# A change to a kernel

A Trainium2 kernel in Tile. Each change is traced through the code before it is run; then its result is given, and at the end why.

## The inputs

From the reference program:

~~~python
D_MODEL = 1024
BATCH = 1
SEQ = 512
DEPTH = 2
HEAD_DIM = 64
GRID_W = 64
ROPE_THETA = 10000.0
NORM_EPS = 1e-6
NEG_INF = -1e30
A_Q_HEADS = 8
A_KV_HEADS = 2
A_RADIUS = 128
B_PAIRS = ((128, 1), (512, 4), (2048, 16))
B_HEADS_PER_GROUP = 2
B_HEADS = B_HEADS_PER_GROUP * len(B_PAIRS)
C_HEADS = 4
C_QK_DIM = 32
C_V_DIM = 2 * C_QK_DIM
C_Q_BLOCK = 128
D_HEADS = 4
NA_ROWS = 8
NA_COLS = 16
D_MLP = 4 * D_MODEL
N_BRANCHES = 4
A_Q_COLS = A_Q_HEADS * HEAD_DIM
A_KV_COLS = A_KV_HEADS * HEAD_DIM
B_COLS = B_HEADS * HEAD_DIM
C_QK_COLS = C_HEADS * 2 * C_QK_DIM
C_V_COLS = C_HEADS * C_V_DIM
D_COLS = D_HEADS * HEAD_DIM
GATE_COLS = N_BRANCHES * D_MODEL
IN_SPLITS = (A_Q_COLS, A_KV_COLS, A_KV_COLS, B_COLS, B_COLS, B_COLS,
             C_QK_COLS, C_QK_COLS, C_V_COLS, D_COLS, D_COLS, D_COLS, GATE_COLS)
IN_COLS = sum(IN_SPLITS)
A_OUT = A_Q_HEADS * HEAD_DIM
B_OUT = B_HEADS_PER_GROUP * HEAD_DIM
C_OUT = C_HEADS * C_V_DIM
D_OUT = D_HEADS * HEAD_DIM
def setup_inputs(seed: int = 0) -> dict:
    key = jax.random.key(seed)
    ks = jax.random.split(key, 19)
    f32 = jnp.float32
    nrm = lambda kk, shape, sc: jax.random.normal(kk, shape, f32) * sc
    gain = lambda kk, shape: 1.0 + 0.02 * jax.random.normal(kk, shape, f32)
    return {
        "x": nrm(ks[0], (BATCH, SEQ, D_MODEL), 1.0),
        "attn_norm_g": gain(ks[1], (DEPTH, D_MODEL)),
        "w_in": nrm(ks[2], (DEPTH, D_MODEL, IN_COLS), D_MODEL ** -0.5),
        "a_qk_norm_g": gain(ks[3], (DEPTH, 2, HEAD_DIM)),
        "a_sink": nrm(ks[4], (DEPTH, A_Q_HEADS), 0.5),
        "b_qk_norm_g": gain(ks[5], (DEPTH, 2, HEAD_DIM)),
        "c_qk_norm_g": gain(ks[6], (DEPTH, 2, C_QK_DIM)),
        "c_lambda": nrm(ks[7], (DEPTH, 4, C_QK_DIM), 0.1),
        "c_subln_g": gain(ks[8], (DEPTH, C_V_DIM)),
        "d_qk_norm_g": gain(ks[9], (DEPTH, 2, HEAD_DIM)),
        "d_rel_bias": nrm(ks[10], (DEPTH, D_HEADS, 2 * NA_ROWS - 1, 2 * NA_COLS - 1), 0.1),
        "w_branch_a": nrm(ks[11], (DEPTH, A_OUT, D_MODEL), A_OUT ** -0.5),
        "w_branch_b": nrm(ks[12], (DEPTH, B_OUT, D_MODEL), B_OUT ** -0.5),
        "w_branch_c": nrm(ks[13], (DEPTH, C_OUT, D_MODEL), C_OUT ** -0.5),
        "w_branch_d": nrm(ks[14], (DEPTH, D_OUT, D_MODEL), D_OUT ** -0.5),
        "w_out": nrm(ks[15], (DEPTH, D_MODEL, D_MODEL), D_MODEL ** -0.5),
        "mlp_norm_g": gain(ks[16], (DEPTH, D_MODEL)),
        "w_up": nrm(ks[17], (DEPTH, D_MODEL, D_MLP), D_MODEL ** -0.5),
        "w_down": nrm(ks[18], (DEPTH, D_MLP, D_MODEL), D_MLP ** -0.5),
    }
def setup_inputs(seed=0):
    import zlib
    import numpy as np
    out = dict(_drawn_inputs(seed))
    spreads = {}
    factors = {'attn_norm_g': 2.954,
     'a_qk_norm_g': 8.0,
     'a_sink': 8.0,
     'b_qk_norm_g': 8.0,
     'c_qk_norm_g': 4.511,
     'c_subln_g': 5.106,
     'd_qk_norm_g': 8.0,
     'd_rel_bias': 6.527}
    for name, (base, spread) in spreads.items():
        noise = np.random.default_rng([zlib.crc32(name.encode()), seed]).standard_normal(out[name].shape)
        drawn = base * np.exp(spread * noise) if base else spread * noise
        out[name] = __import__('jax').numpy.asarray(drawn.astype(out[name].dtype))
    for name, factor in factors.items():
        out[name] = (out[name] * factor).astype(out[name].dtype)
    return out
~~~

## The kernel

This version passes the check below. Parts that the changes do not touch are left out, as marked.

~~~python
import math
from contextlib import ExitStack
import numpy as np
import concourse.bass as bass
import concourse.tile as tile
from concourse import mybir
from concourse.masks import make_identity
F32 = mybir.dt.float32
F32R = mybir.dt.float32r
I32 = mybir.dt.int32
AF = mybir.ActivationFunctionType
ALU = mybir.AluOpType
AX = mybir.AxisListType
PSUM = bass.MemoryType.PSUM
DRAM = bass.MemoryType.DRAM
P = 128
S = 512
NT = S // P
D = 1024
KD = D // P
DEPTH = 2
MLP = 4096
EPS = 1e-6
BIG = 1e30
TOP = 3.0e38
RSQRT_MAGIC = float(0x5F3759DF)
A_Q, A_K, A_V = 0, 512, 640
B_Q, B_K, B_V = 768, 1152, 1536
C_Q, C_K, C_V = 1920, 2176, 2432
D_Q, D_K, D_V = 2688, 2944, 3200
GATES = 3456
class Weights:
    def __init__(self):
        self.units = []
        self.size = 0
    def add(self, layer, name, k0, kk, segs):
        n = sum(w for _, w in segs)
        off = self.size
        self.units.append((off, layer, name, k0, kk, tuple(segs), n))
        self.size += P * kk * n
        return off, n
    def pack(self, mats):
        flat = np.empty(self.size, np.float32)
        for off, layer, name, k0, kk, segs, n in self.units:
            rows = mats[name][layer][k0 * P:(k0 + kk) * P].reshape(kk, P, -1)
            dst = flat[off:off + P * kk * n].reshape(P, kk, n)
            c = 0
            for s, w in segs:
                dst[:, :, c:c + w] = rows[:, :, s:s + w].transpose(1, 0, 2)
                c += w
        return flat
TOTAL_W = DEPTH * (D * 7552 + (512 + 128 + 256 + 256) * D + D * D + 2 * D * MLP)
NSTACK, NV, NPROB, NPT, NYS = 6, 3, 9, 5, 13
NQK = 4
CHAIN = 9.0
NPOOL = 5
NQS = 2
EVAC = 'act'
NLO, NHI, NRAW = 4, 4, 3
NLEFT, NRIGHT, NSPLIT = 3, 6, 2
BACKLOG = 1.0
STREAM = "D0 gD1 D1 A0 A1 gD2 zD2 gD0 zD0 zD1 B0 B1 B2 gA0 zA0 gA2 C0 zA2 gA1 zA1 C1 gB1 zB1 gC1 gB2 gB0 zB0 zB2 gC0 zC1 zC0 gC2 zC2"
class Job:
    def __init__(self, left):
        self.left = left
class Pair:
    def __init__(self, scored, done):
        self.turn, self.left, self.scored, self.done = 0, 2, scored, done
class Plan:
    def __init__(self):
        self.t = {"pe": 0.0, "dve": 0.0, "act": 0.0, "pool": 0.0}
        self.tasks = []
        self.free = {}
    def use(self, engine, us):
        self.t[engine] = max(self.t[engine], self.t["pe"]) + us
    def take(self, what, n=1):
        self.free[what] -= n
        assert self.free[what] >= 0, what
    def give(self, what, n=1):
        self.free[what] += n
    def has(self, what, n=1):
        return lambda: self.free[what] >= n
    def add(self, priority, gen):
        self.tasks.append([priority, len(self.tasks), gen, 0.0])
        self.tasks.sort(key=lambda x: (x[0], x[1]))
    def run(self):
        while self.tasks:
            best, wake = None, None
            for x in self.tasks:
                if callable(x[3]):
                    if x[3]():
                        best = x
                        break
                elif x[3] <= self.t["pe"]:
                    best = x
                    break
                else:
                    wake = x[3] if wake is None else min(wake, x[3])
            if best is None:
                assert wake is not None, "the plan cannot go on"
                self.t["pe"] = wake
                continue
            try:
                got = next(best[2])
            except StopIteration:
                self.tasks.remove(best)
                continue
            if callable(got):
                best[3] = got
            else:
                late = max(0.0, max(self.t["dve"], self.t["act"]) - self.t["pe"])
                best[3] = self.t["pe"] + BACKLOG * late + got if got else 0.0
def size(ap):
    n = 1
    for d in ap.shape[1:]:
        n *= d
    return n
def lambda_init(layer):
    return 0.8 - 0.6 * math.exp(-0.3 * layer)
class Net:
    def __init__(self, ctx, tc, ins, out, depth=DEPTH):
# ... lines 122 to 126 left out
        pool = lambda name, bufs, **kw: ctx.enter_context(tc.tile_pool(name=name, bufs=bufs, **kw))
        self.const = pool("const", 1)
        self.hp = pool("hp", 1)
        self.wp = pool("wp", 1)
        self.mm = pool("mm", 3, space=PSUM)
# ... lines 132 to 134 left out
    def setup(self):
        nc, c, I = self.nc, self.const, self.ins
        self.ident = c.tile([P, P], F32, name="ident")
        make_identity(nc, self.ident)
        self.ident_r = c.tile([P, P], F32R, name="ident_r")
        nc.vector.tensor_copy(self.ident_r, self.ident)
        self.rope64n = c.tile([P, 2, NT, 32], F32, name="rope64n")
        self.rope32n = c.tile([P, 2, NT, 16], F32, name="rope32n")
        nc.sync.dma_start(self.rope64n, I["rope64n"])
        nc.sync.dma_start(self.rope32n, I["rope32n"])
        self.blk = c.tile([P, 2], F32, name="blk")
# ... lines 146 to 148 left out
    def balanced_copy(self, out, in_):
        self.turn ^= 1
        if self.turn:
            self.nc.scalar.copy(out, in_)
        else:
            self.nc.vector.tensor_copy(out, in_)
    def act(self, n):
        self.plan.use("act", 0.06 + n / 1230)
    def dve(self, n, fast=False):
        self.plan.use("dve", 0.07 + n / (1920 if fast else 960))
    def pe(self, n):
        self.plan.t["pe"] += n / 2400
    def split(self, hi, lo, src):
        self.nc.scalar.copy(hi, src)
        self.nc.vector.tensor_tensor(lo, src, hi.bitcast(F32), op=ALU.subtract)
        self.act(size(src))
        self.dve(size(src))
    def transpose(self, out, in_):
        short = in_.dtype == F32R
        self.nc.tensor.transpose(out, in_, self.ident_r if short else self.ident)
        self.pe(128 if short else 256)
    def rsqrt(self, pool, ss, n, scale, tag, eng=None):
        nc = self.nc
        eng = eng or nc.gpsimd
        y = pool.tile([P, n], F32, name=f"rs_y_{tag}", tag=f"rs_y_{tag}")
        v = pool.tile([P, n], F32, name=f"rs_v_{tag}", tag=f"rs_v_{tag}")
        w = pool.tile([P, n], F32, name=f"rs_w_{tag}", tag=f"rs_w_{tag}")
        nc.vector.tensor_scalar(v, ss, scale, EPS, op0=ALU.mult, op1=ALU.add)
        nc.vector.tensor_scalar(y.bitcast(I32), v.bitcast(I32), -0.5, RSQRT_MAGIC, op0=ALU.mult, op1=ALU.add)
        for _ in range(3):
# ... lines 179 to 183 left out
    def unit(self, layer, name, k0, kk, segs):
        nc = self.nc
        off, n = self.W.add(layer, name, k0, kk, segs)
        raw = self.wp.tile([P, kk, n], F32, name="w_raw", tag="w_raw", bufs=NRAW)
        hi = self.wp.tile([P, kk, n], F32R, name="w_hi", tag="w_hi", bufs=NHI)
        lo = self.wp.tile([P, kk, n], F32R, name="w_lo", tag="w_lo", bufs=NLO)
# ... lines 190 to 195 left out
        return hi, lo
    def chunk(self, layer, name, k0, kt, segs, order=None):
        n = sum(w for _, w in segs)
        kk = max(1, min(kt, 768 // n))
        while kt % kk:
            kk -= 1
        got = []
        starts = range(0, kt, kk)
        if order:
            starts = sorted(starts, key=lambda k: max(order.index(k + j) for j in range(kk)))
        for k in starts:
            hi, lo = self.unit(layer, name, k0 + k, kk, segs)
            got += [(k + j, hi[:, j, :], lo[:, j, :]) for j in range(kk)]
        return got
    @staticmethod
    def col_chunks(start, total):
        c, left = start, total
        while left:
            w = 384 if left >= 384 else left
            yield c, w
            c += w
            left -= w
    def mm3(self, ps, st, mv, first, last):
        nc = self.nc
        nc.tensor.matmul(ps, st[0], mv[0], start=first, stop=False)
        nc.tensor.matmul(ps, st[0], mv[1], start=False, stop=False)
        nc.tensor.matmul(ps, st[1], mv[0], start=False, stop=last)
        self.pe(3 * size(mv[0]))
    def tm_steps(self, ps, act, toks, units):
        for i, (k, hi, lo) in enumerate(units):
            self.mm3(ps, (act[0][:, k, toks], act[1][:, k, toks]), (hi, lo), i == 0, i == len(units) - 1)
            if i % 2:
                yield 0
    def fm_steps(self, ps, act, units, c0, toks=slice(0, S)):
        for i, (k, hi, lo) in enumerate(units):
            self.mm3(ps, (hi[:, c0:c0 + P], lo[:, c0:c0 + P]), (act[0][:, k, toks], act[1][:, k, toks]),
                     i == 0, i == len(units) - 1)
            if i % 2:
                yield 0
    def tm_group(self, *args):
        for _ in self.tm_steps(*args):
            pass
    def fm_group(self, *args):
        for _ in self.fm_steps(*args):
            pass
    def squares(self, pool, x, ms):
        junk = pool.tile([P, x.shape[1]], F32, name="norm_sq", tag="norm_sq", bufs=1)
        self.nc.scalar.activation(junk, x, AF.Square, scale=D ** -0.5, accum_out=ms)
    def load_gain(self, pool, gain):
        g = pool.tile([P, D], F32, name="norm_g", tag="norm_g", bufs=1)
        self.nc.sync.dma_start(g, gain.partition_broadcast(P))
        return g
    def norm(self, pool, X, ms, g):
        nc = self.nc
        hi = self.hp.tile([P, KD, S], F32R, name="h_hi", tag="h_hi")
        lo = self.hp.tile([P, KD, S], F32R, name="h_lo", tag="h_lo")
        stt = nc.vector.scalar_tensor_tensor
        for t in range(NT):
            small = lambda name: pool.tile([P, 1], F32, name=name, tag=name, bufs=4)
            v, vh, y, w = small("norm_v"), small("norm_vh"), small("norm_y"), small("norm_w")
            nc.vector.tensor_scalar(v, ms[t][0], EPS, None, op0=ALU.add)
            for part in ms[t][1:]:
                nc.vector.tensor_tensor(v, v, part, op=ALU.add)
            nc.vector.tensor_scalar(y.bitcast(I32), v.bitcast(I32), -0.5, RSQRT_MAGIC, op0=ALU.mult, op1=ALU.add)
            nc.vector.tensor_scalar_mul(vh, v, -0.5)
            for _ in range(3):
                stt(w, y, y, vh, op0=ALU.mult, op1=ALU.mult)
                stt(y, w, 1.5, y, op0=ALU.add, op1=ALU.mult)
            for half in range(2):
                cs = slice(half * S, half * S + S)
                h = pool.tile([P, S], F32, name="norm_h", tag="norm_h", bufs=4)
                stt(h, X[t][:, cs], y, g[:, cs], op0=ALU.mult, op1=ALU.mult)
                ps = self.sps.tile([P, 4, P], F32, name="tp", tag="s")
                for j in range(4):
                    self.transpose(ps[:, j, :], h[:, j * P:(j + 1) * P])
                self.split(hi[:, half * 4:half * 4 + 4, t * P:(t + 1) * P],
                           lo[:, half * 4:half * 4 + 4, t * P:(t + 1) * P], ps)
        return hi, lo
    def load_gains(self, pool, layer):
        nc, I = self.nc, self.ins
        self.gain = {}
        for m, dh in (("a", 64), ("b", 64), ("c", 32), ("d", 64)):
            t = pool.tile([P, 2, dh], F32, name=f"gain_{m}", bufs=1)
# ... lines 279 to 281 left out
        self.sink = pool.tile([P, 8], F32, name="sink", bufs=1)
        nc.sync.dma_start(self.sink, I["a_sink"][layer].partition_broadcast(P))
        self.nsink = pool.tile([P, 8], F32, name="nsink", bufs=1)
        nc.vector.tensor_scalar_mul(self.nsink, self.sink, -1.0)
        lam = pool.tile([P, 4, 32], F32, name="lam", bufs=1)
        nc.sync.dma_start(lam.rearrange("p a d -> p (a d)"),
                          I["c_lambda"][layer].rearrange("a d -> (a d)").partition_broadcast(P))
        pr = pool.tile([P, 2, 32], F32, name="lam_pr", bufs=1)
        nc.vector.tensor_tensor(pr, lam[:, 0:4:2, :], lam[:, 1:4:2, :], op=ALU.mult)
        sm = pool.tile([P, 2], F32, name="lam_sm", bufs=1)
        nc.vector.tensor_reduce(sm, pr, axis=AX.X, op=ALU.add)
        ex = pool.tile([P, 2], F32, name="lam_ex", bufs=1)
        nc.scalar.activation(ex, sm, AF.Exp)
        self.nlam = pool.tile([P, 1], F32, name="nlam", bufs=1)
        nc.vector.tensor_tensor(self.nlam, ex[:, 1:2], ex[:, 0:1], op=ALU.subtract)
        nc.vector.tensor_scalar(self.nlam, self.nlam, -lambda_init(layer), None, op0=ALU.add)
        self.subln = pool.tile([P, 1], F32, name="subln", bufs=1)
        for half in range(2):
# ... lines 300 to 302 left out
    def rope_tables(self, pool, m, cs):
# ... lines 304 to 306 left out
        cg = pool.tile([P, NT, 2, dh], F32, name="cg", tag="cg", bufs=1)
        sg = pool.tile([P, NT, 2, dh], F32, name="sg", tag="sg", bufs=1)
# ... lines 309 to 319 left out
    def flat_gain(self, pool):
        g = self.gain["d"]
        t = pool.tile([P, 2, 64], F32, name="dgain", bufs=1)
        self.nc.vector.tensor_scalar_mul(t[:, 0, :], g[:, 0, :], -(64 ** -0.5))
        self.nc.vector.tensor_copy(t[:, 1, :], g[:, 1, :])
        return t
    def qk_norm(self, pool, ps, t, nq, nk, dh, rope=None, flat=None):
        nc = self.nc
        nh = nq + nk
        n = nh * dh
        hf = dh // 2
        qn = pool.tile([P, nh, dh], F32, name="qk_n", tag="qk_n", bufs=NQK)
        nc.scalar.copy(qn, ps[:, 0:n].rearrange("p (h d) -> p h d", d=dh))
        sq = pool.tile([P, nh, dh], F32, name="qk_sq", tag="qk_sq", bufs=2)
# ... lines 334 to 336 left out
        ss = pool.tile([P, nh], F32, name="qk_ss", tag="qk_ss", bufs=2)
# ... lines 338 to 357 left out
    def halves(self, pool, o, nq, nk, dh):
# ... lines 359 to 361 left out
        if dh == 64:
            b = pool.tile([P, nq + 2 * nk, 2 * dh], F32R, name="qk_s", tag="qk_s", bufs=NQS)
# ... lines 364 to 370 left out
        else:
            b = pool.tile([P, nq + nk, 3 * dh], F32R, name="qk_s", tag="qk_s", bufs=NQS)
# ... lines 373 to 376 left out
        for hi, one, lo, src_hi, src_lo in todo:
# ... lines 378 to 382 left out
    def project(self, pool, layer, job, order, segs, nq, nk, dh, rope=None, flat=None, plain=False, vcols=True):
        nc, plan = self.nc, self.plan
        nh = nq + nk
# ... lines 386 to 395 left out
        job.slots = count
# ... lines 397 to 401 left out
        units = self.chunk(layer, "in", 0, KD, segs)
        stacks = [pool.tile([P, 2, S], F32 if plain else F32R, name="stack", tag="stack", bufs=NSTACK) for _ in range(count)]
        at = {x: stacks[i // 2][0:rows, i % 2, :] for i, x in enumerate(blocks)}
# ... lines 405 to 413 left out
        if vcols:
            vt = pool.tile([P, NT, 4, 64], F32 if plain else F32R, name="v", tag="v", bufs=NV)
# ... lines 416 to 419 left out
        for t in range(NT):
            toks = slice(t * P, (t + 1) * P)
            tm_width = width if order != "col" else n
            ps = self.mm.tile([P, S], F32, name="mm", tag="mm")
# ... lines 424 to 436 left out
        if vcols and order == "col":
            ps = self.mm.tile([P, S], F32, name="mm", tag="mm")
# ... lines 439 to 442 left out
    def turn_heads(self, job, stacks, os, t, blocks, rows, order):
        yield CHAIN
        for s, st in enumerate(stacks):
            tp = self.sps.tile([P, 2, 2, P], os[0].dtype, name="tp", tag="s")
# ... lines 447 to 466 left out
    def evacuate(self, out, in_):
        if EVAC == "act" or EVAC == "bal" and self.plan.t["act"] <= self.plan.t["dve"]:
            self.nc.scalar.copy(out, in_)
            self.act(size(in_))
        else:
            self.nc.vector.tensor_copy(out, in_)
            self.dve(size(in_))
    def turn_values(self, pool, job, ps, vt):
        v_t = pool.tile([P, S], F32, name="v_t", tag="pt", bufs=NPT)
        self.nc.scalar.copy(v_t.rearrange("p (b g e) -> p g b e", b=4, e=4), ps.rearrange("p (g b e) -> p g b e", b=4, e=4))
        yield 0.5
        tp = self.sps.tile([P, NT, P], F32, name="tp", tag="s")
        for t in range(NT):
            self.transpose(tp[:, t, :], v_t[:, t * P:(t + 1) * P])
        for v in range(2):
            src = tp.rearrange("p t (h d) -> p t h d", d=64)[:, :, v, :]
            self.split(vt[:, :, 3 * v, :], vt[:, :, 1 + v, :], src)
        job.left -= 1
        yield 0
    def drop_heads(self, job, n=None):
        n = job.slots if n is None else n
        self.plan.give("stack", n)
        job.slots -= n
    def drop_values(self, job):
        self.plan.give("v", job.vslots)
    def scores(self, ps, q, ks, qc, kc):
        for i, k in enumerate(ks):
            self.nc.tensor.matmul(ps, q[:, qc], k[:, kc], start=i == 0, stop=i == len(ks) - 1)
            self.pe(size(ps))
    def values(self, pool, yp, prob_of, blocks, vt, half, first, last):
        nc = self.nc
        mm = nc.tensor.matmul
        queue = []
        def turn(kb, qbs):
            n = len(qbs) * P
            tp = self.sps.tile([P, S], F32, name="tp", tag="s")
            for i, qb in enumerate(qbs):
                self.transpose(tp[:, i * P:(i + 1) * P], prob_of(qb, kb))
            hi = pool.tile([P, S], F32R, name="pt_hi", tag="pt", bufs=NPT)
            lo = pool.tile([P, S], F32R, name="pt_lo", tag="pt", bufs=NPT)
            self.split(hi[:, 0:n], lo[:, 0:n], tp[:, 0:n])
            queue.append((kb, qbs[0] * P, n, hi, lo))
        def product(start, end):
            kb, q0, n, hi, lo = queue.pop(0)
            v = vt[:, kb, 2 * half:2 * half + 2, :].rearrange("p a d -> p (a d)")
            o = yp[:, q0:q0 + n]
            mm(o, v, hi[:, 0:n], start=start, stop=False, skip_group_check=True)
            mm(o, v, lo[:, 0:n], start=False, stop=end, skip_group_check=True)
            self.pe(2 * n)
# ... lines 516 to 521 left out
    def y_tiles(self, pool):
        return (pool.tile([P, S], F32R, name="y_hi", tag="ys", bufs=NYS),
                pool.tile([P, S], F32R, name="y_lo", tag="ys", bufs=NYS))
    def gather(self, pool, yp, y, half):
        here, there = (slice(64 * h, 64 * h + 64) for h in (half, 1 - half))
        rest = pool.tile([P, S], F32, name="y_rest", tag="prob2", bufs=1)
        self.nc.scalar.copy(rest[here, :], yp[there, :])
        self.nc.vector.tensor_tensor(y[here, :], yp[here, :], rest[here, :], op=ALU.add)
        self.act(S)
        self.dve(S)
    def may_store(self, m):
        return lambda: self.plan.free["ys"] >= 2
    def store(self, pool, m, src, back=lambda x: x):
        self.plan.take("ys", 2)
        self.need_y[m] -= 2
        y = self.y_tiles(pool)
        self.split(back(y[0]), back(y[1]), src)
        self.ys[m].append(y)
    def local_head(self, pool, m, pair, jobs, q, k, vt, mask_of, sink, half, back=None):
# ... lines 541 to 545 left out
        negm = pool.tile([P, NT], F32, name="negm", tag="negm", bufs=3)
        den = pool.tile([P, NT], F32, name="den", tag="den", bufs=3)
        probs = []
        for b in range(NT):
            k0, k1 = max(0, b - 1), min(NT, b + 2)
            n = (k1 - k0) * P
            sp = self.sps.tile([P, S], F32, name="s", tag="s")
            self.scores(sp[:, 0:n], q, k, slice(b * P, (b + 1) * P), slice(k0 * P, k1 * P))
            pr = pool.tile([P, S], F32, name="prob", tag="prob", bufs=NPROB)
# ... lines 555 to 567 left out
        if sink is not None:
            es = pool.tile([P, NT], F32, name="es", tag="es", bufs=2)
            nc.scalar.activation(es, negm, AF.Exp, bias=self.sink[:, sink:sink + 1])
            nc.vector.tensor_tensor(den, den, es, op=ALU.add)
        rd = pool.tile([P, NT], F32, name="rden", tag="rden", bufs=3)
        nc.vector.reciprocal(rd, den)
        for b, (pr, k0, n) in enumerate(probs):
# ... lines 575 to 579 left out
        yp = self.yps.tile([P, S], F32, name="y", tag="y")
        if half == 0:
            pair.turn += 0.5
        at = lambda qb, kb: probs[qb][0][:, (kb - probs[qb][1]) * P:(kb - probs[qb][1] + 1) * P]
# ... lines 584 to 586 left out
        if half == 0:
            yield plan.has("prob")
            plan.take("prob")
            pair.y = pool.tile([P, S], F32, name="y_sum", tag="prob", bufs=NPROB)
# ... lines 591 to 601 left out
    def mixer_a(self, pool, layer):
        nc, plan = self.nc, self.plan
        memo = {}
        def rope():
            if "r" not in memo:
                memo["r"] = self.rope_tables(pool, "a", self.rope64n)
            return memo["r"]
        order = [0, 4, 1, 5, 2, 6, 3, 7]
        jobs = [Job(2 + 1), Job(2 + 1)]
        chunks = [
            self.project(pool, layer, jobs[0], "nat", [(A_Q + 64 * h, 64) for h in order[:2]] + [(A_K, 128), (A_V, 128)],
                         2, 2, 64, rope),
            self.project(pool, layer, jobs[1], "nat", [(A_Q + 64 * h, 64) for h in order[2:]], 6, 0, 64, rope, vcols=False),
        ]
        def mask_of():
            if "m" not in memo:
                memo["m"] = pool.tile([P, 384], F32, name="mask_a", tag="mask", bufs=1)
                nc.sync.dma_start(memo["m"], self.ins["mask_a"])
            mask = memo["m"]
            return lambda b, k0: mask[:, (k0 - b + 1) * P:(min(NT, b + 2) - b + 1) * P]
        for p in range(4):
            def scored(p=p):
                self.drop_heads(jobs[1 if p else 0], 1)
                if p == 3:
                    self.drop_heads(jobs[0])
# ... lines 627 to 631 left out
    def mixer_d(self, pool, layer):
        nc, plan, I = self.nc, self.plan, self.ins
        flat = self.flat_gain(pool)
        jobs = [Job(2 + 1), Job(2 + 1)]
        chunks = []
        for p in range(2):
# ... lines 638 to 640 left out
            def mask_of(half, p=p, pair=pair):
                if half == 0:
                    pair.full = pool.tile([P, 2, 896], F32, name="d_full", tag="mask", bufs=1)
                    for h in range(2):
                        nc.sync.dma_start(pair.full[:, h, :], I["mask_d"])
                        plan.take("prob")
                        bias = pool.tile([P, 384], F32, name="d_bias", tag="prob", bufs=NPROB)
# ... lines 648 to 662 left out
        def rope():
            if "r" not in memo:
                memo["r"] = self.rope_tables(pool, "b", self.rope64n)
            return memo["r"]
        jobs = [Job(2 + 1) for _ in range(3)]
        chunks = []
# ... lines 669 to 673 left out
    def dilated(self, pool, jobs):
        nc, plan = self.nc, self.plan
        yield lambda: all(j.left == 0 for j in jobs) and plan.free["prob"] >= 6
        mask = pool.tile([P, 896 + 256], F32, name="mask_b", tag="mask", bufs=1)
# ... lines 678 to 680 left out
        for i in range(2):
# ... lines 682 to 684 left out
            den = pool.tile([P, NT, 2], F32, name="den2", tag="den2", bufs=2)
            dsum = pool.tile([P, NT], F32, name="den", tag="den", bufs=3)
            rd = pool.tile([P, NT], F32, name="rden", tag="rden", bufs=3)
            wide = []
            thin = [pool.tile([P, 2, 2 * P], F32, name="prob_n", tag="prob", bufs=NPROB) for _ in range(2)]
            for c in range(NT):
                cs = slice(c * P, (c + 1) * P)
                sp = self.sps.tile([P, S], F32, name="s", tag="s")
# ... lines 693 to 697 left out
                sq = self.sps.tile([P, S], F32, name="s", tag="s")
# ... lines 699 to 702 left out
                m0 = pool.tile([P, 2], F32, name="negm2", tag="negm2", bufs=4)
                pw = pool.tile([P, S], F32, name="prob", tag="prob", bufs=NPROB)
# ... lines 705 to 727 left out
            yp = self.yps.tile([P, S], F32, name="y", tag="y")
# ... lines 729 to 731 left out
            for g in (1, 2):
                tp = self.sps.tile([P, S], F32, name="tp", tag="s")
                for c in range(NT):
                    self.transpose(tp[:, c * P:(c + 1) * P], thin[c // 2][:, c % 2, (g - 1) * P:g * P])
                pt = pool.tile([P, S], F32, name="pt_p", tag="pt", bufs=NPT)
# ... lines 737 to 748 left out
            if i == 0:
                plan.take("prob")
                y = pool.tile([P, S], F32, name="y_sum", tag="prob", bufs=NPROB)
# ... lines 752 to 762 left out
        def rope():
            if "r" not in memo:
                memo["r"] = self.rope_tables(pool, "c", self.rope32n)
            return memo["r"]
        jobs = [Job(2 + 1) for _ in range(2)]
        chunks = []
# ... lines 769 to 775 left out
    def differential(self, pool, job, pair, i):
# ... lines 777 to 780 left out
        for b in range(NT):
            negm = pool.tile([P, 2], F32, name="negm2", tag="negm2", bufs=4)
            den = pool.tile([P, 2], F32, name="denc", tag="denc", bufs=3)
            sps = [self.sps.tile([P, S], F32, name="s", tag="s") for _ in range(2)]
# ... lines 785 to 787 left out
            for c in range(2):
                nc.vector.tensor_reduce(negm[:, c:c + 1], sps[c], axis=AX.X, op=ALU.min)
                pr = pool.tile([P, S], F32, name="prob", tag="prob", bufs=NPROB) if c == 0 else \
                    pool.tile([P, S], F32, name="prob2", tag="prob2", bufs=1)
# ... lines 792 to 795 left out
            rd = pool.tile([P, 2], F32, name="rdenc", tag="rdenc", bufs=3)
# ... lines 797 to 811 left out
        yp = self.yps.tile([P, S], F32, name="y", tag="y")
# ... lines 813 to 817 left out
        if i == 0:
            plan.take("prob")
            pair.y = pool.tile([P, S], F32, name="y_sum", tag="prob", bufs=NPROB)
# ... lines 821 to 827 left out
        ysq = pool.tile([P, S], F32, name="c_y2", tag="prob2", bufs=1)
# ... lines 829 to 831 left out
        sp = self.sps.tile([P, S], F32, name="s", tag="s")
# ... lines 833 to 835 left out
        ms = pool.tile([P, 2 * NT], F32, name="c_ms", tag="c_ms", bufs=2)
        nc.vector.tensor_copy(ms, sp[:, 0:2 * NT])
        r = self.rsqrt(pool, ms, 2 * NT, 1.0 / 64, "c")
        rb = pool.tile([P, 2 * NT, 64], F32, name="c_rb", tag="prob2", bufs=1)
# ... lines 840 to 842 left out
        tp = self.sps.tile([P, NT, P], F32, name="tp", tag="s")
# ... lines 844 to 849 left out
    def gates(self, pool, layer, m, c0, w):
        nc, plan = self.nc, self.plan
        units = self.chunk(layer, "in", 0, KD, [(GATES + m * D + c0, w)])
        for f in range(0, w, P):
# ... lines 854 to 856 left out
            gp = self.mm.tile([P, S], F32, name="mm", tag="mm")
            yield from self.fm_steps(gp, self.hT, units, f)
            sg = pool.tile([P, S], F32, name="sig", tag="ys", bufs=NYS)
# ... lines 860 to 862 left out
    def branch(self, pool, layer, m, c0, w, merged, turn):
# ... lines 864 to 866 left out
        units = self.chunk(layer, f"branch_{'abcd'[m]}", 0, len(ys), [(c0, w)])
        for f in range(0, w, P):
            ft = (c0 + f) // P
            sg = self.sig[m][c0 + f]
            zp = self.mm.tile([P, S], F32, name="mm", tag="mm")
# ... lines 872 to 887 left out
    def attention(self, layer):
        nc, tc, I, plan = self.nc, self.tc, self.ins, self.plan
        with tc.tile_pool(name=f"attn{layer}", bufs=1) as pool:
            self.load_gains(pool, layer)
            merged = pool.tile([P, KD, S], F32, name="merged")
# ... lines 893 to 916 left out
            def all_of():
                for x in stream:
                    yield from x
            plan.add(5, all_of())
            plan.run()
            hi = self.hp.tile([P, KD, S], F32R, name="m_hi", tag="h_hi")
            lo = self.hp.tile([P, KD, S], F32R, name="m_lo", tag="h_lo")
            for f in self.merges:
                nc.scalar.activation(hi[:, f, :], merged[:, f, :], AF.Copy, scale=0.5)
                nc.vector.scalar_tensor_tensor(lo[:, f, :], merged[:, f, :], 0.5, hi[:, f, :].bitcast(F32),
                                               op0=ALU.mult, op1=ALU.subtract)
        return hi, lo
    def add_rows(self, pool, X, act, layer, name, k0, ms=None, order=None, out=None):
        nc = self.nc
        chunks = list(self.col_chunks(0, D)) if ms is None else [(0, 256), (256, 384), (640, 384)]
        for i, (c0, w) in enumerate(chunks):
            units = self.chunk(layer, name, k0, KD, [(c0, w)], order)
            for t in range(NT):
                ps = self.mm.tile([P, S], F32, name="mm", tag="mm")
                self.tm_group(ps[:, 0:w], act, slice(t * P, (t + 1) * P), units)
                x = X[t][:, c0:c0 + w]
                nc.vector.tensor_tensor(x, x, ps[:, 0:w], op=ALU.add)
                if out is not None:
                    nc.sync.dma_start(out[t * P:(t + 1) * P, c0:c0 + w], x)
                if ms is not None:
                    part = pool.tile([P, 1], F32, name=f"ms{i}", tag=f"ms{i}", bufs=4)
                    self.squares(pool, x, part)
                    ms[t].append(part)
    def up(self, pool, layer, j, u):
        nc = self.nc
        for c0, w in self.col_chunks(0, D):
            units = self.chunk(layer, "up", 0, KD, [(j * D + c0, w)])
            tiles = [self.mm.tile([P, S], F32, name="mm", tag="mm") for _ in range(w // P)] if j == 0 and c0 == 0 else None
            if tiles:
                for ts in (slice(0, S // 2), slice(S // 2, S)):
                    for f in range(w // P):
                        self.fm_group(tiles[f][:, ts], self.hT, units, f * P, ts)
            for f in range(0, w, P):
                ft = (c0 + f) // P
                if tiles:
                    ps = tiles[f // P]
                else:
                    ps = self.mm.tile([P, S], F32, name="mm", tag="mm")
                    self.fm_group(ps, self.hT, units, f)
                r = pool.tile([P, S], F32, name="relu", tag="relu", bufs=2)
                nc.scalar.activation(r, ps, AF.Relu)
                nc.scalar.activation(u[:, ft, :], r, AF.Square)
                yield
    def left_sums(self, pool, x, eng):
        h, kh = S // 2, KD // 2
        x11, x12, x21, x22 = x[:, 0:kh, 0:h], x[:, kh:, 0:h], x[:, 0:kh, h:], x[:, kh:, h:]
        def put(src):
            hi = pool.tile([P, kh, h], F32R, name="l_hi", tag="l_hi", bufs=NLEFT)
            lo = pool.tile([P, kh, h], F32R, name="l_lo", tag="l_lo", bufs=NLEFT)
            self.split(hi, lo, src)
            return hi, lo
        def total(a, b, op):
            s = pool.tile([P, kh, h], F32, name="l_sum", tag="l_sum", bufs=2)
            eng.tensor_tensor(s, a, b, op=op)
            return s
        yield put(x11)
        s1 = total(x21, x22, ALU.subtract)
        yield put(s1)
        s2 = total(s1, x11, ALU.subtract)
        yield put(s2)
        yield put(total(s2, x12, ALU.add))
        yield put(total(x11, x21, ALU.subtract))
        yield put(x12)
        yield put(x22)
    def right_sums(self, pool, layer, name, k0, eng):
        nc = self.nc
        kk, n = 2, D // 2
        def load(kh, nh):
            got = []
            for k in range(k0 + kh * 4, k0 + kh * 4 + 4, kk):
                off, _ = self.W.add(layer, name, k, kk, [(nh * n, n)])
                raw = pool.tile([P, kk, n], F32, name="r_raw", tag="r_raw", bufs=NRIGHT)
                nc.sync.dma_start(raw, self.ins["wflat"][off:off + P * kk * n].rearrange("(p k n) -> p k n", p=P, k=kk))
                got.append(raw)
            return got
        def put(raws):
            got = []
            for raw in raws:
                hi = pool.tile([P, kk, n], F32R, name="r_hi", tag="r_hi", bufs=NSPLIT)
                lo = pool.tile([P, kk, n], F32R, name="r_lo", tag="r_lo", bufs=NSPLIT)
                self.split(hi, lo, raw)
                got += [(hi[:, k, :], lo[:, k, :]) for k in range(kk)]
            return got
        def add(to, of):
            for a, b in zip(to, of):
                eng.tensor_tensor(a, a, b, op=ALU.add)
        w11 = load(0, 0)
        yield put(w11)
        w12 = load(0, 1)
        add(w11, w12)
        yield put(w11)
        w22 = load(1, 1)
        add(w11, w22)
        yield put(w11)
        yield put(w22)
        add(w12, w22)
        yield put(w12)
        w21 = load(1, 0)
        yield put(w21)
        add(w11, w21)
        yield put(w11)
    def add_product(self, pool, X, x, layer, name, k0, alone, ms=None, out=None):
        nc = self.nc
        n = D // 2
        bank = {}
        def onto(t, nh, ps, op, last=False):
            x = X[t][:, nh * n:nh * n + n]
            nc.vector.tensor_tensor(x, x, ps, op=op)
            if last and out is not None:
                nc.sync.dma_start(out[t * P:(t + 1) * P, nh * n:nh * n + n], x)
            if last and ms is not None:
                part = pool.tile([P, 1], F32, name=f"ms{len(ms[t])}", tag=f"ms{len(ms[t])}", bufs=4)
                self.squares(pool, x, part)
                ms[t].append(part)
        eng = nc.gpsimd if alone else nc.vector
        left, right = self.left_sums(pool, x, nc.vector), self.right_sums(pool, layer, name, k0, eng)
        for p, ((hi, lo), w) in enumerate(zip(left, right)):
            if p in (0, 1):
                bank[p] = [self.sps.tile([P, S], F32, name="u", tag="s") for _ in range(2)]
            ps = bank[p % 2] if p < 5 else [self.mm.tile([P, S], F32, name="mm", tag="mm") for _ in range(2)]
            fresh = p in (0, 1, 5, 6)
            for k, (whi, wlo) in enumerate(w):
                first, end = fresh and k == 0, k == len(w) - 1
                for q in range(2):
                    toks = slice(q * P, (q + 1) * P)
                    for i, (a, b) in enumerate(((hi, whi), (hi, wlo), (lo, whi))):
                        nc.tensor.matmul(ps[q], a[:, k, toks], b, start=first and i == 0, stop=end and i == 2,
                                         skip_group_check=True)
                        self.pe(n)
            for q in range(2):
                if p == 0:
                    onto(q, 0, ps[q], ALU.add)
                elif p == 1:
                    onto(2 + q, 1, ps[q], ALU.add)
                elif p == 2:
                    onto(q, 1, ps[q], ALU.subtract)
                elif p == 3:
                    onto(q, 1, ps[q], ALU.add, True)
                elif p == 4:
                    onto(2 + q, 0, ps[q], ALU.add)
                    onto(2 + q, 1, ps[q], ALU.subtract, True)
                elif p == 5:
                    onto(q, 0, ps[q], ALU.add, True)
                else:
                    onto(2 + q, 0, ps[q], ALU.add, True)
            yield
    def run(self):
        nc, tc, I = self.nc, self.tc, self.ins
        x_dram = [I["x"][t * P:(t + 1) * P, :] for t in range(NT)]
        with tc.tile_pool(name="first", bufs=1) as pool:
            X = [pool.tile([P, D], F32, name=f"x0_{t}") for t in range(NT)]
            nc.sync.dma_start(X[0], x_dram[0])
            g = self.load_gain(pool, I["attn_norm_g"][0])
            for t in range(1, NT):
                nc.sync.dma_start(X[t], x_dram[t])
            self.setup()
            ms = []
            for t in range(NT):
                ms.append([pool.tile([P, 1], F32, name="ms0", tag="ms0", bufs=4)])
                self.squares(pool, X[t], ms[t][0])
            self.hT = self.norm(pool, X, ms, g)
        for layer in range(self.depth):
            act = self.attention(layer)
            last = layer == self.depth - 1
            with tc.tile_pool(name=f"mlp{layer}", bufs=1) as pool:
                X = [pool.tile([P, D], F32, name=f"x_{t}") for t in range(NT)]
                for t in range(NT):
                    nc.sync.dma_start(X[t], x_dram[t])
                g = self.load_gain(pool, I["mlp_norm_g"][layer])
                ms = [[] for _ in range(NT)]
                self.add_rows(pool, X, act, layer, "out", 0, ms, self.merges)
                self.hT = self.norm(pool, X, ms, g)
                if not last:
                    g = self.load_gain(pool, I["attn_norm_g"][layer + 1])
                prev = None
                for j in range(4):
                    u = pool.tile([P, KD, S], F32, name="u", tag="u", bufs=2)
                    for _ in self.up(pool, layer, j, u):
                        if prev is not None:
                            next(prev, None)
                    end = j == 3
                    ms = [[] for _ in range(NT)] if end and not last else None
                    prev = self.add_product(pool, X, u, layer, "down", j * KD, end, ms, self.out if end and last else None)
                for _ in prev:
                    pass
                if not last:
                    xs = self.dram.tile([S, D], F32, name=f"x_save{layer}")
                    x_dram = [xs[t * P:(t + 1) * P, :] for t in range(NT)]
                    for t in range(NT):
                        nc.sync.dma_start(x_dram[t], X[t])
                    self.hT = self.norm(pool, X, ms, g)
PLACE = np.arange(S)
TOKEN = PLACE // P * P + 4 * (PLACE % 32) + PLACE % P // 32
GRID = np.stack([TOKEN[16 * (np.arange(P) // 4) + 4 * b + np.arange(P) % 4] for b in range(NT)])
GRID_ROW, GRID_COL = GRID // 64, GRID % 64
def constants():
    def rope(tokens, dim):
        inv = (np.float32(10000.0) ** (-np.arange(0, dim, 2, dtype=np.float32) / np.float32(dim))).astype(np.float32)
        ang = (tokens[..., None].astype(np.float32) * inv).astype(np.float32)
        return np.ascontiguousarray(np.stack([np.cos(ang), np.sin(ang)], axis=1).astype(np.float32))
# ... lines 1122 to 1128 left out
    parts = []
    for b, k0, n in ((1, 0, 3), (0, 0, 2), (3, 2, 2)):
# ... lines 1131 to 1136 left out
def relative(bias):
    n, h = bias.shape[:2]
    dr = GRID_ROW[0:3].reshape(1, -1) - GRID_ROW[1][:, None] + 7
    dc = GRID_COL[0:3].reshape(1, -1) - GRID_COL[1][:, None] + 15
    wide = np.concatenate([bias.reshape(n, h, -1), np.zeros((n, h, 1), bias.dtype)], axis=2)
    return np.ascontiguousarray(wide[:, :, np.where((dc >= 0) & (dc < 31), dr * 31 + dc, 15 * 31)])
SMALL = ["attn_norm_g", "a_qk_norm_g", "a_sink", "b_qk_norm_g", "c_qk_norm_g", "c_lambda", "c_subln_g",
         "d_qk_norm_g", "mlp_norm_g"]
def kernel(**inputs):
# ... lines 1146 to 1151 left out
    ins = {k: nc.dram_tensor(f"in_{k}", s, F32, kind="ExternalInput").ap() for k, s in shapes.items()}
    out = nc.dram_tensor("out_y", (S, D), F32, kind="ExternalOutput").ap()
# ... lines 1154 to 1164 left out
~~~

## The check

Each version is built for the chip and then run in the instruction-level simulator with its race detector on. The run must end, and the outputs must be finite and agree with the reference within bounds. A version can fail by a data race, a semaphore race, a deadlock, NaN or inf, wrong values, a read of memory that it has not written, or a refusal by the build. The simulator fills memory that was never written with NaN and refuses most reads of bytes that still belong to an earlier tile. Tile gives a tile its slot at its first write; tiles of one tag take their slots in the order in which the code first writes them, while other ready work may be reordered; a deadlock over slots is found when the kernel is built.

## Change 1, to the kernel above

~~~diff
--- before.py
+++ after.py
@@ -245,7 +245,7 @@
         g = pool.tile([P, D], F32, name="norm_g", tag="norm_g", bufs=1)
         self.nc.sync.dma_start(g, gain.partition_broadcast(P))
         return g
-    def norm(self, pool, X, ms, g):
+    def norm(self, pool, X, ms, g, tag="norm_h", bufs=2):
         nc = self.nc
         hi = self.hp.tile([P, KD, S], F32R, name="h_hi", tag="h_hi")
         lo = self.hp.tile([P, KD, S], F32R, name="h_lo", tag="h_lo")
@@ -261,9 +261,10 @@
             for _ in range(3):
                 stt(w, y, y, vh, op0=ALU.mult, op1=ALU.mult)
                 stt(y, w, 1.5, y, op0=ALU.add, op1=ALU.mult)
+            both = pool.tile([P, 2, S], F32, name=tag, tag=tag, bufs=bufs)
             for half in range(2):
                 cs = slice(half * S, half * S + S)
-                h = pool.tile([P, S], F32, name="norm_h", tag="norm_h", bufs=4)
+                h = both[:, half, :]
                 stt(h, X[t][:, cs], y, g[:, cs], op0=ALU.mult, op1=ALU.mult)
                 ps = self.sps.tile([P, 4, P], F32, name="tp", tag="s")
                 for j in range(4):
@@ -926,9 +927,8 @@
                 nc.vector.scalar_tensor_tensor(lo[:, f, :], merged[:, f, :], 0.5, hi[:, f, :].bitcast(F32),
                                                op0=ALU.mult, op1=ALU.subtract)
         return hi, lo
-    def add_rows(self, pool, X, act, layer, name, k0, ms=None, order=None, out=None):
+    def add_rows(self, pool, X, act, layer, name, k0, ms=None, order=None, out=None, chunks=((0, 256), (256, 384), (640, 384))):
         nc = self.nc
-        chunks = list(self.col_chunks(0, D)) if ms is None else [(0, 256), (256, 384), (640, 384)]
         for i, (c0, w) in enumerate(chunks):
             units = self.chunk(layer, name, k0, KD, [(c0, w)], order)
             for t in range(NT):
@@ -1020,21 +1020,14 @@
         yield put(w21)
         add(w11, w21)
         yield put(w11)
-    def add_product(self, pool, X, x, layer, name, k0, alone, ms=None, out=None):
+    def add_product(self, pool, X, x, layer, name, k0):
         nc = self.nc
         n = D // 2
         bank = {}
-        def onto(t, nh, ps, op, last=False):
+        def onto(t, nh, ps, op):
             x = X[t][:, nh * n:nh * n + n]
             nc.vector.tensor_tensor(x, x, ps, op=op)
-            if last and out is not None:
-                nc.sync.dma_start(out[t * P:(t + 1) * P, nh * n:nh * n + n], x)
-            if last and ms is not None:
-                part = pool.tile([P, 1], F32, name=f"ms{len(ms[t])}", tag=f"ms{len(ms[t])}", bufs=4)
-                self.squares(pool, x, part)
-                ms[t].append(part)
-        eng = nc.gpsimd if alone else nc.vector
-        left, right = self.left_sums(pool, x, nc.vector), self.right_sums(pool, layer, name, k0, eng)
+        left, right = self.left_sums(pool, x, nc.vector), self.right_sums(pool, layer, name, k0, nc.vector)
         for p, ((hi, lo), w) in enumerate(zip(left, right)):
             if p in (0, 1):
                 bank[p] = [self.sps.tile([P, S], F32, name="u", tag="s") for _ in range(2)]
@@ -1056,14 +1049,14 @@
                 elif p == 2:
                     onto(q, 1, ps[q], ALU.subtract)
                 elif p == 3:
-                    onto(q, 1, ps[q], ALU.add, True)
+                    onto(q, 1, ps[q], ALU.add)
                 elif p == 4:
                     onto(2 + q, 0, ps[q], ALU.add)
-                    onto(2 + q, 1, ps[q], ALU.subtract, True)
+                    onto(2 + q, 1, ps[q], ALU.subtract)
                 elif p == 5:
-                    onto(q, 0, ps[q], ALU.add, True)
+                    onto(q, 0, ps[q], ALU.add)
                 else:
-                    onto(2 + q, 0, ps[q], ALU.add, True)
+                    onto(2 + q, 0, ps[q], ALU.add)
             yield
     def run(self):
         nc, tc, I = self.nc, self.tc, self.ins
@@ -1090,26 +1083,29 @@
                 g = self.load_gain(pool, I["mlp_norm_g"][layer])
                 ms = [[] for _ in range(NT)]
                 self.add_rows(pool, X, act, layer, "out", 0, ms, self.merges)
-                self.hT = self.norm(pool, X, ms, g)
+                self.hT = self.norm(pool, X, ms, g, "r_raw", NRIGHT)
                 if not last:
                     g = self.load_gain(pool, I["attn_norm_g"][layer + 1])
                 prev = None
                 for j in range(4):
                     u = pool.tile([P, KD, S], F32, name="u", tag="u", bufs=2)
-                    for _ in self.up(pool, layer, j, u):
-                        if prev is not None:
+                    for i, _ in enumerate(self.up(pool, layer, j, u)):
+                        if prev is not None and (j < 3 or i):
                             next(prev, None)
-                    end = j == 3
-                    ms = [[] for _ in range(NT)] if end and not last else None
-                    prev = self.add_product(pool, X, u, layer, "down", j * KD, end, ms, self.out if end and last else None)
-                for _ in prev:
-                    pass
+                    if j < 3:
+                        prev = self.add_product(pool, X, u, layer, "down", j * KD)
+                hi = self.hp.tile([P, KD, S], F32R, name="u_hi", tag="h_hi")
+                lo = self.hp.tile([P, KD, S], F32R, name="u_lo", tag="h_lo")
+                for k in range(KD):
+                    self.split(hi[:, k, :], lo[:, k, :], u[:, k, :])
+                ms = [[] for _ in range(NT)] if not last else None
+                self.add_rows(pool, X, (hi, lo), layer, "down", 3 * KD, ms, None, self.out if last else None, ((0, S), (S, S)))
                 if not last:
                     xs = self.dram.tile([S, D], F32, name=f"x_save{layer}")
                     x_dram = [xs[t * P:(t + 1) * P, :] for t in range(NT)]
                     for t in range(NT):
                         nc.sync.dma_start(x_dram[t], X[t])
-                    self.hT = self.norm(pool, X, ms, g)
+                    self.hT = self.norm(pool, X, ms, g, "r_raw", NRIGHT)
 PLACE = np.arange(S)
 TOKEN = PLACE // P * P + 4 * (PLACE % 32) + PLACE % P // 32
 GRID = np.stack([TOKEN[16 * (np.arange(P) // 4) + 4 * b + np.arange(P) % 4] for b in range(NT)])
~~~

### Trace

1. The hunks, in order.
- `norm`: new parameters `tag="norm_h", bufs=2`. One tile `both` [P, 2, S] per token block replaces two [P, S] tiles with bufs=4, and `h = both[:, half, :]`.
- `add_rows`: `chunks` becomes a parameter whose default is the three-chunk list.
- `add_product`: drops `alone`, `ms`, `out`, the output DMA and the squares; the right sums now always run on `nc.vector`.
- `run`: both norms in the mlp pool take tag `r_raw`, bufs NRIGHT. Products are made for j = 0..2 only. At j == 3 the first trip skips `next(prev)`. `u` of j = 3 is split into `u_hi`/`u_lo` on tags `h_hi`/`h_lo`. `add_rows` then runs on "down" with chunks `((0, S), (S, S))`.

2. `norm` sizes. In pool `first`, the old tag held 4 x 2048 = 8192 bytes; the new one holds 2 x 4096 = 8192. In the mlp pool, `r_raw` is [P, 2, 512] F32, 4096 bytes, the same as `both`, with 6 slots, so 8 KiB of `norm_h` goes away. Is each half written before the transposes read it? `stt(h, X[t][:, cs], y, g[:, cs], ...)` writes all 512 columns of the half, then four 128-column transposes read them. All operands of that `stt` lie in SBUF at partition 0. Covered.

3. Sharing `r_raw`. The first norm takes four slots before any `right_sums` exists, and their last reads are transposes in that norm, so nothing holds them later. In `right_sums` w11, w12, w22 hold 6 slots. w21 then takes the two of w22, whose last reader was `add(w12, w22)`. The final norm comes after all three products. No wait cycle arises from this tag.

4. Does dropping trip 0 at j == 3 lose a product? `up` runs chunks 384, 384, 256, hence 3 + 3 + 2 = 8 yields. `left_sums` yields x11, s1, s2, s2+x12, x11-x21, x12, x22: seven. `right_sums` yields w11, w11+w12, that plus w22, w22, w12+w22, w21, w11+w12+w22+w21: seven. At j = 1 and 2 eight `next` calls give seven products and one default. At j == 3, i = 1..7 gives seven calls, and the seventh runs p == 6 through both `onto` calls before its `yield`. Nothing is lost, and the removed `for _ in prev` drain has no work left.

5. Who reads the old `h_hi` when `u_hi` takes its slot? The pool hp has one slot per tag. The readers of `self.hT` are the `fm_group` calls of `up`, all written before `u_hi`. The last group does not depend on `u_hi`. `u_hi[:, k, :]` is written by `split` for k = 0..7 from `u[:, k, :]`, which `nc.scalar.activation(u[:, ft, :], r, AF.Square)` filled for ft = 0..7. Rows 3*KD..3*KD+7 of "down" match `j * KD` at j = 3, so the arithmetic is the intended one. In the final norm, `h_hi` is taken again after the `add_rows` matmuls; that order is possible provided those matmuls can finish.

6. The "out" call of `add_rows`. `ms` was given before, so the old list was (0,256), (256,384), (640,384), equal to the default. Unchanged.

7. The "down" call, width 512. PSUM: `ps[:, 0:w]` is 512 fp32, 2048 bytes, one bank, which the Trainium skill's PSUM page allows. Now `chunk`: n = 512, `kk = max(1, min(kt, 768 // n))` = min(8, 1) = 1. `starts` is range(0, 8, 1), so eight calls of `unit`. Each makes `w_hi` with bufs=NHI and `w_lo` with bufs=NLO, both 4. A tile [P, 1, 512] is smaller than the 768-element slot, so bytes are no issue; the count is.

8. How many units did other widths need? For w = 384, kk = 2: four units. For w = 256, 768 // 256 = 3, lowered to 2 because 8 % 3 != 0: four units. Four slots exactly cover these. The new width asks for eight units against four slots.

9. Can the eight rotate through four slots? `got` holds all eight, and then `for t in range(NT)` calls `tm_group`, whose loop reads every unit for each t. Unit 0 (k = 0) is read by t = 0, 1, 2 and 3. Its slot is free only after t = 3 has read it. Unit 4 is the fifth `w_hi` tile and its first write needs one of the slots of units 0..3, each of which has a reader in t = 3.

10. Might the scheduler let the matmuls of t = 3 on units 0..3 go ahead of those of t = 0 on units 4..7? `self.mm` has three bufs, tag `mm`. The `ps` tiles of t = 0, 1, 2 take all three. The tile of t = 3 gets a slot at its first write only after `nc.tensor.tensor`-side work of t = 0, 1 or 2 is complete and read.

11. Correction to step 10's wording: the release of a `ps` tile follows `nc.vector.tensor_tensor(x, x, ps[:, 0:w], op=ALU.add)`, and that add depends on the whole group, k = 7 included. Tiles of one tag are first written in code order, so t = 3 takes the slot of an earlier group. The circle is: `w_hi` of unit 4 waits for the t = 3 read of a unit 0..3; t = 3 waits for an `mm` slot; the `mm` slot waits for the add of an earlier group; that group waits for unit 4. Reordering ready work cannot open it, since none of these four is ready. `w_lo` closes the same circle.

12. Do left-out lines matter? Lines 190 to 195 of `unit` are left out, but the `tile` lines with their bufs are printed, and the returned `hi, lo` must be written per unit for the matmuls to have data. `w_raw` with three slots rotates freely, being read only for the split.

13. Remaining places. The output DMA after the add of each (t, chunk) covers columns 0..511 and 512..1023 once each. `ms0` and `ms1` have four slots each for four parts, and their earlier holders were last read in the first norm. `ms[t]` then has two parts, which `norm` sums. Weight volume is 2 x 8 x P x 512 = 1024 x 1024, as before. These hold.

14. Weighing. Products, norm sharing, `h_hi` reuse and packing all hold. The one fault is the width-512 chunk: eight live weight units in four slots, locked through the three `mm` banks on every schedule, first in layer 0. The forecast is a slot deadlock found while the kernel is being built.

Verdict before the run: it deadlocks (chance of passing: 3 in 100).

### Result

The version deadlocked.

~~~text
DeadlockException: Deadlock detected!
Tile w_hi_9262 (needed by I-9265, InstTensorCopy from kernel.py::162) is waiting for a slot of tag 'w_hi' (without tag= or offset=, a tile's tag is its name) of pool 'wp' (bufs=4); all of that tag's slots are held by w_hi_9238, w_hi_9244, w_hi_9250, w_hi_9256.
Tile w_raw_9279 (needed by I-9282, InstDMACopy from kernel.py::190) is waiting for a slot of tag 'w_raw' (without tag= or offset=, a tile's tag is its name) of pool 'wp' (bufs=3); all of that tag's slots are held by w_raw_9261, w_raw_9267, w_raw_9273.
Tile mm_9372 (needed by I-9373, InstMatmult from kernel.py::220) is waiting for a slot of tag 'mm' (without tag= or offset=, a tile's tag is its name) of pool 'mm' (bufs=3); all of that tag's slots are held by mm_9285, mm_9314, mm_9343.
If the tiles on a line above must be live at the same time, raise bufs= for their tag or give some of them another tag.
  line 1150, in kernel: with tile.TileContext(nc, schedule_with_timeline_sim=True) as tc, ExitStack() as ctx:
~~~

## Trying a fix

Steps 7 to 11 found this fault. w_hi_9262 is the fifth unit against bufs=4; w_hi_9238 to w_hi_9256 await the t = 3 reads; mm_9372, the t = 3 sum, waits behind mm_9285, mm_9314 and mm_9343. w_raw_9279 only queues behind the stalled splits.

~~~diff
--- before.py
+++ after.py
@@ -1100,5 +1100,5 @@
                     self.split(hi[:, k, :], lo[:, k, :], u[:, k, :])
                 ms = [[] for _ in range(NT)] if not last else None
-                self.add_rows(pool, X, (hi, lo), layer, "down", 3 * KD, ms, None, self.out if last else None, ((0, S), (S, S)))
+                self.add_rows(pool, X, (hi, lo), layer, "down", 3 * KD, ms, None, self.out if last else None)
                 if not last:
                     xs = self.dram.tile([S, D], F32, name=f"x_save{layer}")
~~~

Without the argument, the default widths 256, 384 and 384 give kk = 2 and four units per chunk, exactly the four slots, as in the "out" call. The columns still add to 1024, and every part tag ms0, ms1, ms2 has four slots. No slot grows. The remaining risk is a second fault the deadlock hid, in the h_hi reuse or the r_raw sharing; neither shows a wait cycle in the printed lines, so passing is likely. Chance of passing: 90 in 100.

The patched version passed the check.

The run confirms that widths 256, 384 and 384 build and pass the check; the patched version was not run on a chip. The patch cures the fault and adds no order. It gives up the two 512-column chunks of the change, so the new `chunks` parameter is passed by no printed call. `chunk` still does not compare its unit count with NHI and NLO; where `kt` is 8, a check there would catch a later width above 384, but it would also refuse a caller that reads each unit in a single group, where the slots can rotate.

## Why change 1 failed

The rule is Tile's: a slot is taken at first write, in code order within a tag, and freed after the last reader, so units that every token block reads must all have slots at once unless the accumulators of all blocks fit too. Before the change, `add_rows` used widths of at most 384, four units, and "down" went through `add_product`, which takes its right-hand splits from `r_hi` and `r_lo`.

On a chip. The build stops while the instructions are being ordered, so no program exists and nothing reaches a chip.

The trace in hindsight. The forecast before the first run was right, and by the real cause. Steps 7 to 11 decided it, and the patched version's pass agrees with them.

Step 12 is false where it says "`w_raw` with three slots rotates freely". Once the split of unit 4 is blocked, units 4, 5 and 6 hold the three slots and unit 7 waits. Step 12 also noted left-out lines of `unit`, but the verdict did not need them.

Step 11's claim that `w_lo` closes the same circle is not reported by the message, and no run tested it alone. The message bears out step 14's layer: the ids from `mm_9285` to `mm_9314` are 29 apart, which is the `ps` tile, 24 matmuls, the add, and the two tiles and one activation of the `ms` branch. The branch with only `out` set would give 27, so this is layer 0.

To carry over. When a change alters the column width given to a helper that loads all its weight units before looping over token blocks, recompute the unit count from the width and compare it with the slots of the weight tags and with the accumulator tiles that could release them.
